# A change to a kernel

A Trainium2 kernel in Tile. Each change is traced through the code before it is run; then its result is given, and at the end why.

## The inputs

From the reference program:

~~~python
D_MODEL = 1024
BATCH = 1
SEQ = 512
DEPTH = 2
N_BRANCH = 4
MIX_W = D_MODEL // N_BRANCH
HEAD_DIM = 64
CONV_A_K = 31
NA_HEADS = MIX_W // HEAD_DIM
NA_ROWS = 8
NA_COLS = 16
GRID_W = 64
DIL_HEADS = MIX_W // HEAD_DIM
DIL_PAIRS = ((128, 1), (512, 4), (2048, 16))
SWA_Q_HEADS = MIX_W // HEAD_DIM
SWA_KV_HEADS = SWA_Q_HEADS // 2
SWA_WINDOW = 128
Q_BLOCK = 128
ROPE_THETA = 500000.0
ROPE_DIMS = HEAD_DIM // 4
D_FF = 2816
FFN_CONV_K = 3
EPS = 1e-6
NEG_INF = -1e30
IN_SIZES = (
    N_BRANCH * D_MODEL,
    2 * MIX_W,
    3 * NA_HEADS * HEAD_DIM,
    3 * DIL_HEADS * HEAD_DIM,
    SWA_Q_HEADS * HEAD_DIM,
    2 * SWA_KV_HEADS * HEAD_DIM,
)
N_IN = sum(IN_SIZES)
IN_SPLITS = [int(s) for s in np.cumsum(IN_SIZES)[:-1]]
kernel_name = 'hybrid_gated_parallel_encoder'
_drawn_inputs = setup_inputs
def setup_inputs(seed: int = 0) -> dict:
    key = jax.random.key(seed)
    ks = jax.random.split(key, 24)
    f32 = jnp.float32
    def nrm(k, shape, scale):
        return jax.random.normal(k, shape, f32) * scale
    def gain(k, shape):
        return 1.0 + 0.02 * jax.random.normal(k, shape, f32)
    return {
        'x': nrm(ks[0], (BATCH, SEQ, D_MODEL), 1.0),
        'g_mix': gain(ks[1], (DEPTH, D_MODEL)),
        'w_in': nrm(ks[2], (DEPTH, D_MODEL, N_IN), D_MODEL ** -0.5),
        'gate_b': nrm(ks[3], (DEPTH, N_BRANCH, D_MODEL), 0.01),
        'a_conv_w': nrm(ks[4], (DEPTH, CONV_A_K, MIX_W), CONV_A_K ** -0.5),
        'a_conv_b': nrm(ks[5], (DEPTH, MIX_W), 0.01),
        'a_ln_g': gain(ks[6], (DEPTH, MIX_W)),
        'a_ln_b': nrm(ks[7], (DEPTH, MIX_W), 0.01),
        'na_qn': gain(ks[8], (DEPTH, HEAD_DIM)),
        'na_kn': gain(ks[9], (DEPTH, HEAD_DIM)),
        'na_rpb': nrm(ks[10], (DEPTH, NA_HEADS, 2 * NA_ROWS - 1, 2 * NA_COLS - 1), 0.1),
        'dil_qn': gain(ks[11], (DEPTH, HEAD_DIM)),
        'dil_kn': gain(ks[12], (DEPTH, HEAD_DIM)),
        'swa_qn': gain(ks[13], (DEPTH, HEAD_DIM)),
        'swa_kn': gain(ks[14], (DEPTH, HEAD_DIM)),
        'swa_sink': nrm(ks[15], (DEPTH, SWA_Q_HEADS), 1.0),
        'w_branch': nrm(ks[16], (DEPTH, N_BRANCH, MIX_W, D_MODEL), MIX_W ** -0.5),
        'w_out': nrm(ks[17], (DEPTH, D_MODEL, D_MODEL), D_MODEL ** -0.5),
        'g_ffn': gain(ks[18], (DEPTH, D_MODEL)),
        'w_up': nrm(ks[19], (DEPTH, D_MODEL, 2 * D_FF), D_MODEL ** -0.5),
        'ffn_conv_w': nrm(ks[20], (DEPTH, FFN_CONV_K, 2 * D_FF), FFN_CONV_K ** -0.5),
        'ffn_conv_b': nrm(ks[21], (DEPTH, 2 * D_FF), 0.01),
        'w_down': nrm(ks[22], (DEPTH, D_FF, D_MODEL), D_FF ** -0.5),
    }
def setup_inputs(seed=0):
    import zlib
    import numpy as np
    out = dict(_drawn_inputs(seed))
    spreads = {}
    factors = {'g_mix': 4.214,
     'gate_b': 8.0,
     'a_conv_b': 5.786,
     'a_ln_g': 4.534,
     'a_ln_b': 8.0,
     'na_qn': 8.0,
     'na_kn': 8.0,
     'na_rpb': 5.194,
     'dil_qn': 8.0,
     'dil_kn': 8.0,
     'swa_qn': 8.0,
     'swa_kn': 8.0,
     'swa_sink': 8.0,
     'g_ffn': 2.801,
     'ffn_conv_b': 5.59}
    for name, (base, spread) in spreads.items():
        noise = np.random.default_rng([zlib.crc32(name.encode()), seed]).standard_normal(out[name].shape)
        drawn = base * np.exp(spread * noise) if base else spread * noise
        out[name] = __import__('jax').numpy.asarray(drawn.astype(out[name].dtype))
    for name, factor in factors.items():
        out[name] = (out[name] * factor).astype(out[name].dtype)
    return out
~~~

## The kernel

This version passes the check below.

~~~python
from contextlib import ExitStack
from itertools import chain
import numpy as np
import concourse.bass as bass
from concourse import mybir
F32 = mybir.dt.float32
F32R = mybir.dt.float32r
I32 = mybir.dt.int32
AF = mybir.ActivationFunctionType
ALU = mybir.AluOpType
AX = mybir.AxisListType
PSUM = bass.MemoryType.PSUM
P = 128
L = 2
D = 1024
S = 512
KT = D // P
NB = S // P
DFF = 2816
NF = DFF // P
EPS = 1e-6
BIG = 1e30
EB = 4
CONV_STEP = 3
_PAR = {}
_npar = 0
for _n, _w in (('g_mix', 8), ('g_ffn', 8), ('gate_b', 32), ('a_conv_w', 62), ('a_conv_b', 2), ('ln_g', 2),
               ('ln_b', 2), ('ffn_conv_w', 132), ('ffn_conv_b', 44), ('qkg', 6), ('ropeg', 64), ('sink', 4)):
    _PAR[_n] = _npar
    _npar += _w
NPAR = _npar
C_ID, C_ONE, C_DIL, C_SWA, C_COS, C_SIN = 0, 128, 256, 1152, 1536, 1600
NCST = 1664
ORDER = (1, 2, 0, 3)
COL_A, COL_NA, COL_DIL, COL_SWA = 4096, 4608, 5376, 6144
def weight_units():
    units = []
    for k in range(0, 8, 2):
        units.append(('in_t', (COL_NA, 512, k, 2), 1024))
    for j in range(2):
        units.append(('in_d', COL_NA + 512 + j * P, 1024))
    for j in (2, 0, 3, 1):
        units.append(('in_d', COL_A + j * P, 1024))
    for k in range(0, 8, 2):
        units.append(('in_t', (COL_DIL, 512, k, 2), 1024))
    for k in range(0, 8, 4):
        units.append(('in_t', (COL_DIL + 512, 256, k, 4), 1024))
    for n in ORDER:
        for d in range(8):
            units.append(('in_d', n * D + d * P, 1024))
            if d in (1, 4):
                units.append(('branch', (n, d // 4), 1024))
        if n == ORDER[0]:
            for k in range(0, 8, 2):
                units.append(('in_t', (COL_SWA, 512, k, 2), 1024))
    for d in range(8):
        units.append(('out', d, 1024))
    for i in range(NF):
        units.append(('up', i * P, 1024))
        units.append(('up', DFF + i * P, 1024))
    for m in range(8):
        for k0, kn in ((0, 8), (8, 7), (15, 7)):
            units.append(('down', (m, k0, kn), kn * P))
    return units
UNITS = weight_units()
WLEN = sum(u[2] for u in UNITS) * P
def pack_weights(w_in, w_branch, w_out, w_up, w_down):
    out = np.empty((L, WLEN), np.float32)
    for l in range(L):
        off = 0
        for kind, a, n in UNITS:
            dst = out[l, off:off + n * P]
            off += n * P
            if kind == 'in_t':
                c, w, k0, kn = a
                src = w_in[l][k0 * P:(k0 + kn) * P, c:c + w].reshape(kn, P, w).transpose(1, 0, 2)
            elif kind == 'branch':
                b, h = a
                src = w_branch[l][b].reshape(2, P, 8, P)[:, :, 4 * h:4 * h + 4].transpose(1, 2, 0, 3)
            elif kind == 'down':
                m, k0, kn = a
                src = w_down[l][k0 * P:(k0 + kn) * P, m * P:(m + 1) * P].reshape(kn, P, P).transpose(1, 0, 2)
            else:
                w, c = {'in_d': (w_in, a), 'up': (w_up, a), 'out': (w_out, 0 if kind != 'out' else a * P)}[kind]
                src = w[l][:, c:c + P].reshape(8, P, P).transpose(1, 0, 2)
            dst.reshape(src.shape)[...] = src
    return out
def pack_params(i):
    out = np.empty((L, P, NPAR), np.float32)
    def put(l, name, arr):
        out[l, :, _PAR[name]:_PAR[name] + arr.shape[1]] = arr
    for l in range(L):
        put(l, 'g_mix', i['g_mix'][l].reshape(8, P).T)
        put(l, 'g_ffn', i['g_ffn'][l].reshape(8, P).T)
        put(l, 'gate_b', i['gate_b'][l].reshape(32, P).T)
        put(l, 'a_conv_w', i['a_conv_w'][l].reshape(31, 2, P).transpose(2, 1, 0).reshape(P, 62))
        put(l, 'a_conv_b', i['a_conv_b'][l].reshape(2, P).T)
        put(l, 'ln_g', i['a_ln_g'][l].reshape(2, P).T)
        put(l, 'ln_b', i['a_ln_b'][l].reshape(2, P).T)
        put(l, 'ffn_conv_w', i['ffn_conv_w'][l].reshape(3, 44, P).transpose(2, 1, 0).reshape(P, 132))
        put(l, 'ffn_conv_b', i['ffn_conv_b'][l].reshape(44, P).T)
        cols, rope = [], []
        for name in ('na_qn', 'na_kn', 'dil_qn', 'dil_kn', 'swa_qn', 'swa_kn'):
            g = i[name][l]
            if not name.startswith('na'):
                rope.append(g[:16])
                g = np.concatenate([np.ones(16, np.float32), g[16:]])
            cols.append(np.concatenate([g, g]))
        put(l, 'qkg', np.stack(cols, 1))
        put(l, 'ropeg', np.broadcast_to(np.concatenate(rope), (P, 64)))
        put(l, 'sink', np.broadcast_to(i['swa_sink'][l], (P, 4)))
    return out
def na_tables(rpb):
    c_of = np.arange(S) // 8
    r_of = np.arange(S) % 8
    parts = []
    pad = np.concatenate([rpb.reshape(L, 4, -1), np.full((L, 4, 1), -BIG, np.float32)], -1)
    for blk, k0, k1 in ((1, 0, 384), (0, 0, 256), (3, 256, 512)):
        q = blk * P + np.arange(P)
        k = np.arange(k0, k1)
        cq, rq, ck, rk = c_of[q][:, None], r_of[q][:, None], c_of[k][None], r_of[k][None]
        cs = np.clip(cq - 8, 0, 48)
        ok = (ck >= cs) & (ck < cs + 16)
        idx = np.where(ok, (rk - rq + 7) * 31 + np.where(ok, ck - cq + 15, 0), 15 * 31)
        parts.append(pad[:, :, idx])
    return np.ascontiguousarray(np.concatenate(parts, -1), np.float32)
def constants():
    c = np.zeros((P, NCST), np.float32)
    c[:, C_ID:C_ID + P] = np.eye(P)
    c[:, C_ONE:C_ONE + P] = 1.0
    p = np.arange(P)[:, None]
    d = np.arange(896)[None] - p - 384
    cnt = (np.abs(d) <= 64).astype(int) + ((d % 4 == 0) & (np.abs(d) <= 256)) + (d % 16 == 0)
    c[:, C_DIL:C_DIL + 896] = np.where(cnt > 0, np.log(np.maximum(cnt, 1)), -BIG)
    d = np.arange(384)[None] - P - p
    c[:, C_SWA:C_SWA + 384] = np.where(np.abs(d) <= 128, 0.0, -BIG)
    inv = np.power(500000.0, -(np.arange(0, 16, 2) / 16.0)).astype(np.float32)
    ang = (np.arange(S, dtype=np.float32)[:, None] * inv[None]).astype(np.float32).astype(np.float64)
    cos, sin = np.cos(ang), np.sin(ang)
    c[:, C_COS:C_COS + 64] = np.concatenate([cos, cos], 1).reshape(NB, P, 16).transpose(1, 0, 2).reshape(P, 64)
    c[:, C_SIN:C_SIN + 64] = np.concatenate([sin, -sin], 1).reshape(NB, P, 16).transpose(1, 0, 2).reshape(P, 64)
    return c
class Trunk:
    LOOK = 2
    def __init__(self, nc, tc, xT, W, PAR, TB, CST, out):
        self.nc, self.tc = nc, tc
        self.xT, self.W, self.PAR, self.TB, self.CST, self.out = xT, W, PAR, TB, CST, out
    def weights(self, upto, ahead=3000, parts=1):
        nc = self.nc
        while self.w_emitted < min(upto, len(self.w_list)):
            l, off, n = self.w_list[self.w_emitted]
            with self.tc.high_priority(offset=ahead):
                raw = self.wpool.tile([P, 1024], F32, name="w_raw", tag="w_raw", bufs=2)
                hi = self.wpool.tile([P, 1024], F32R, name="w_hi", tag="w_hi", bufs=3)
                lo = self.wpool.tile([P, 1024], F32R, name="w_lo", tag="w_lo", bufs=3)
                src = self.W[l, off:off + n * P].rearrange("(p c) -> p c", p=P)
                for i in range(parts):
                    s = slice(i * n // parts, (i + 1) * n // parts)
                    nc.sync.dma_start(raw[:, s], src[:, s])
                for i in range(parts):
                    s = slice(i * n // parts, (i + 1) * n // parts)
                    nc.scalar.activation(hi[:, s], raw[:, s], AF.Copy)
                    nc.vector.tensor_tensor(lo[:, s], raw[:, s], hi[:, s].bitcast(F32), ALU.subtract)
            self.w_ready.append((hi, lo))
            self.w_emitted += 1
    def unit(self):
        self.weights(self.w_used + self.LOOK)
        self.w_used += 1
        return self.w_ready.pop(0)
    def mm(self):
        return self.psum.tile([P, 512], F32, name="mm", tag="mm", bufs=4)
    def aux(self):
        return self.psum.tile([P, 512], F32, name="aux", tag="aux", bufs=4)
    def prod(self, ps, wh, wl, xh, xl, start, stop):
        mm = self.nc.tensor.matmul
        mm(ps, lhsT=wh, rhs=xh, start=start, stop=False)
        mm(ps, lhsT=wh, rhs=xl, start=False, stop=False)
        self.last_mm = mm(ps, lhsT=wl, rhs=xh, start=False, stop=stop)
    def after_mm(self, ins):
        info = mybir.DependencyInfo(mybir.DependencyClass.NoSync, mybir.DependencyReason.SCHED_ONLY)
        self.tc.add_manual_dep(ins.ins, self.last_mm.ins.name, info, reason="pace")
    def block(self, ps):
        hi, lo = self.unit()
        for k in range(KT):
            s = slice(k * P, (k + 1) * P)
            self.prod(ps, hi[:, s], lo[:, s], self.Xh[k], self.Xl[k], k == 0, k == KT - 1)
    def rsqrt(self, pool, x, shape, y):
        v = self.nc.vector
        ii = pool.tile(shape, I32, name="rs_i", tag="rs_i", bufs=2)
        q = pool.tile(shape, F32, name="rs_q", tag="rs_q", bufs=2)
        v.tensor_single_scalar(ii, x.bitcast(I32), 1, ALU.logical_shift_right)
        v.tensor_scalar(y.bitcast(I32), ii, -1.0, float(0x5f3759df), ALU.mult, ALU.add)
        for _ in range(3):
            v.scalar_tensor_tensor(q, y, -0.5, y, ALU.mult, ALU.mult)
            v.tensor_tensor(q, q, x, ALU.mult)
            v.scalar_tensor_tensor(y, q, 1.5, y, ALU.add, ALU.mult)
    def par(self, name, i, rows=slice(None)):
        c = _PAR[name] + i
        return self.prm[rows, c:c + 1]
    def start_norm(self, g):
        self.norm_g = g
        self.sqacc = self.norm.tile([P, S], F32, name="sqacc", tag="RB", bufs=1)
        self.Xh, self.Xl = [], []
    def norm_tile(self, d, xn, pool):
        nc = self.nc
        g = self.par(self.norm_g, d)
        xh = self.xpool.tile([P, S], F32R, name=f"xh{d}", tag=f"xh{d}", bufs=1)
        xl = self.xpool.tile([P, S], F32R, name=f"xl{d}", tag=f"xl{d}", bufs=1)
        nc.scalar.activation(xh, xn, AF.Copy, scale=g)
        nc.vector.scalar_tensor_tensor(xl, xn, g, xh.bitcast(F32), ALU.mult, ALU.subtract)
        self.Xh.append(xh)
        self.Xl.append(xl)
        if d == 0:
            nc.scalar.activation(self.sqacc, xn, AF.Square)
        else:
            sq = pool.tile([P, S], F32, name="sq", tag="sq", bufs=2)
            nc.scalar.activation(sq, xn, AF.Square)
            nc.vector.tensor_tensor(self.sqacc, self.sqacc, sq, ALU.add)
    def finish_norm(self, delay):
        nc = self.nc
        sqacc = self.sqacc
        self.rstd = self.norm.tile([P, NB], F32, name="rstd", tag="rstd", bufs=2)
        rstd = self.rstd
        def work():
            for _ in range(delay):
                yield
            ps = self.aux()
            for b in range(NB):
                nc.tensor.matmul(ps[:, b:b + 1], lhsT=sqacc[:, b * P:(b + 1) * P],
                                 rhs=self.cst[:, C_ONE:C_ONE + 1], start=True, stop=True)
            v = self.norm.tile([P, NB], F32, name="ms", tag="ms", bufs=2)
            nc.vector.tensor_scalar(v, ps[:, 0:NB], 1.0 / D, EPS, ALU.mult, ALU.add)
            self.rsqrt(self.norm, v, [P, NB], rstd)
            dg = self.scratch()
            for b in range(NB):
                nc.vector.tensor_scalar(dg[:, b * P:(b + 1) * P], self.cst[:, C_ID:C_ID + P], rstd[:, b:b + 1], None, ALU.mult)
            yield
            ps = self.aux()
            nc.tensor.matmul(ps, lhsT=self.cst[:, C_ONE:C_ONE + P], rhs=dg, start=True, stop=True)
            self.RB = self.norm.tile([P, S], F32, name="RB", tag="RB", bufs=1)
            nc.scalar.activation(self.RB, ps, AF.Copy)
            yield
        self.side.append(work())
    def glu(self):
        nc = self.nc
        for j in range(2):
            u = self.gp.tile([P, 542], F32, name="cv", tag="cv", bufs=4)
            nc.gpsimd.memset(u[:, 0:15], 0.0)
            nc.gpsimd.memset(u[:, 527:542], 0.0)
            ps = self.mm()
            self.block(ps)
            self.tick()
            t = self.gp.tile([P, S], F32, name="t1", tag="t1", bufs=2)
            nc.vector.tensor_tensor(t, ps, self.RB, ALU.mult)
            th = self.gp.tile([P, S], F32, name="th", tag="th", bufs=2)
            nc.scalar.activation(th, t, AF.Tanh, scale=0.5)
            ps = self.mm()
            self.block(ps)
            self.tick()
            a = self.gp.tile([P, S], F32, name="t1", tag="t1", bufs=2)
            nc.vector.scalar_tensor_tensor(a, ps, 0.5, self.RB, ALU.mult, ALU.mult)
            nc.vector.scalar_tensor_tensor(u[:, 15:527], th, 1.0, a, ALU.add, ALU.mult)
            self.glu_u.append(u)
    def conv(self):
        nc = self.nc
        v = nc.vector
        accs = []
        for j in range(2):
            u = self.glu_u[j]
            acc = self.gp.tile([P, 542], F32, name="cv", tag="cv", bufs=4)[:, :S]
            w = lambda t: self.par('a_conv_w', j * 31 + t)
            v.tensor_scalar(acc, u[:, 0:S], w(0), self.par('a_conv_b', j), ALU.mult, ALU.add)
            for t in range(1, 31):
                self.after_mm(v.scalar_tensor_tensor(acc, u[:, t:t + S], w(t), acc, ALU.mult, ALU.add))
                if t % CONV_STEP == 0:
                    yield
            accs.append(acc)
        mv = self.norm.tile([P, NB, 2], F32, name="mv", tag="mv", bufs=1)
        st = self.norm.tile([P, NB, 6], F32, name="bst", tag="bst", bufs=1)
        pss = []
        for h in range(2):
            ps = self.aux()
            for b in range(2):
                for j in range(2):
                    tb = 2 * h + b
                    nc.tensor.transpose(out=ps[:, (b * 2 + j) * P:(b * 2 + j + 1) * P],
                                        in_=accs[j][:, tb * P:(tb + 1) * P], identity=self.ident)
            for b in range(2):
                v.bn_stats(st[:, 2 * h + b, :], ps[:, b * 256:(b + 1) * 256])
                v.bn_aggr(mv[:, 2 * h + b, :], st[:, 2 * h + b, :])
            pss.append(ps)
        ve = self.norm.tile([P, NB], F32, name="ms", tag="ms", bufs=2)
        v.tensor_scalar(ve, mv[:, :, 1], 1.0, EPS, ALU.mult, ALU.add)
        r = self.norm.tile([P, NB], F32, name="rln", tag="rln", bufs=1)
        self.rsqrt(self.norm, ve, [P, NB], r)
        uns = []
        for h in range(2):
            un = self.gp.tile([P, 542], F32, name="cv", tag="cv", bufs=4)
            for b in range(2):
                tb = 2 * h + b
                v.tensor_scalar(un[:, b * 256:(b + 1) * 256], pss[h][:, b * 256:(b + 1) * 256], mv[:, tb, 0:1],
                                r[:, tb:tb + 1], ALU.subtract, ALU.mult)
            uns.append(un)
        yield
        yh, yl = self.y_tiles()
        for j in range(2):
            ps = self.aux()
            for tb in range(NB):
                nc.tensor.transpose(out=ps[:, tb * P:(tb + 1) * P],
                                    in_=uns[tb // 2][:, (tb % 2) * 256 + j * P:(tb % 2) * 256 + (j + 1) * P],
                                    identity=self.ident)
            z = self.gp.tile([P, 542], F32, name="cv", tag="cv", bufs=4)
            nc.scalar.activation(z[:, :S], ps, AF.Identity, scale=self.par('ln_g', j), bias=self.par('ln_b', j))
            th = self.gp.tile([P, S], F32, name="th", tag="th", bufs=2)
            nc.scalar.activation(th, z[:, :S], AF.Tanh, scale=0.5)
            v.scalar_tensor_tensor(z[:, :S], th, 1.0, z[:, :S], ALU.add, ALU.mult)
            nc.scalar.activation(yh[:, j, :], z[:, :S], AF.Copy, scale=0.5)
            v.scalar_tensor_tensor(yl[:, j, :], z[:, :S], 0.5, yh[:, j, :].bitcast(F32), ALU.mult, ALU.subtract)
            yield
        self.Y[0] = (yh, yl)
    def y_tiles(self):
        return [self.gp.tile([P, 2, S], F32R, name=n, tag=n, bufs=2) for n in ("yh", "yl")]
    def token_major(self, width, units, kk):
        pss = [self.mm() for _ in range(NB)]
        for u in range(units):
            hi, lo = self.unit()
            for j in range(kk):
                k = u * kk + j
                s = slice(j * width, (j + 1) * width)
                for b in range(NB):
                    t = slice(b * P, (b + 1) * P)
                    mm = self.nc.tensor.matmul
                    mm(pss[b][:, :width], lhsT=self.Xh[k][:, t], rhs=hi[:, s], start=k == 0, stop=False)
                    mm(pss[b][:, :width], lhsT=self.Xh[k][:, t], rhs=lo[:, s], start=False, stop=False)
                    self.last_mm = mm(pss[b][:, :width], lhsT=self.Xl[k][:, t], rhs=hi[:, s], start=False,
                                      stop=k == KT - 1)
            self.tick()
        return pss
    def qk_stats(self, Q, nq, nk, rope):
        nc = self.nc
        v = nc.vector
        H = nq + nk
        ss = self.ap.tile([P, NB, 8], F32, name="ss", tag="ss", bufs=2)
        for b in range(NB):
            sq = self.ap.tile([P, S], F32, name="sqq", tag="e", bufs=EB)
            nc.scalar.activation(sq[:, :H * 64], Q[b][:, :H * 64], AF.Square)
            v.tensor_reduce(ss[:, b, :H], sq[:, :H * 64].rearrange("p (h e) -> p h e", e=64), AX.X, ALU.add)
        v.tensor_scalar(ss[:, :, :H], ss[:, :, :H], 1.0 / 64, EPS, ALU.mult, ALU.add)
        rn = self.rsqrt8(ss, H)
        Qv = [q[:, :H * 64].rearrange("p (h e) -> p h e", e=64) for q in Q]
        if rope is not None:
            g = nc.gpsimd
            for b in range(NB):
                A = self.ap.tile([P, 8, 16], F32, name="rA", tag="rA", bufs=1)
                B = self.ap.tile([P, 8, 16], F32, name="rB", tag="rB", bufs=1)
                for t, h0, h1 in ((rope, 0, nq), (rope + 1, nq, H)):
                    x = Qv[b][:, h0:h1, 0:16]
                    c = self.rope_c[t][:, b, :].unsqueeze(1).broadcast_to([P, h1 - h0, 16])
                    s = self.rope_s[t][:, b, :].unsqueeze(1).broadcast_to([P, h1 - h0, 16])
                    g.tensor_tensor(A[:, h0:h1], x, c, ALU.mult)
                    g.tensor_tensor(B[:, h0:h1], x, s, ALU.mult)
                g.tensor_tensor(Qv[b][:, :, 0:8], A[:, :H, 0:8], B[:, :H, 8:16], ALU.add)
                g.tensor_tensor(Qv[b][:, :, 8:16], A[:, :H, 8:16], B[:, :H, 0:8], ALU.add)
        for b in range(NB):
            v.tensor_tensor(Qv[b], Qv[b], rn[:, b, :H].unsqueeze(2).broadcast_to([P, H, 64]), ALU.mult)
        return Q, Qv
    def qk_norm(self, Q, Qv, nq, nk, gcol):
        nc = self.nc
        v = nc.vector
        H = nq + nk
        perm = gcol == 0
        QS = self.ap.tile([P, 4, S], F32R, name="QS", tag="QS", bufs=1)
        KH = self.ap.tile([P, 4, S], F32R, name="KH", tag="KH", bufs=1)
        KL = self.ap.tile([P, 4, S], F32R, name="KL", tag="KL", bufs=1)
        self.qk = (QS, KH, KL)
        gq, gk = self.qg[:, gcol:gcol + 1], self.qg[:, gcol + 1:gcol + 2]
        def at(t, rows, hs, b):
            if perm:
                return t.rearrange("p h (c r) -> p h r c", r=8)[rows, hs, 2 * b:2 * b + 2]
            return t[rows, hs, b * P:(b + 1) * P]
        def src(ps, rows, n):
            if perm:
                return ps[rows, :n * P].rearrange("p (h r c) -> p h r c", r=2, c=64)
            return ps[rows, :n * P].rearrange("p (h t) -> p h t", t=P)
        def lo(dst, drows, s_, g, hi, hrows, heads, b):
            if perm:
                for n, h in enumerate(heads):
                    v.scalar_tensor_tensor(at(dst, drows, h, b), s_[:, n], g, at(hi, hrows, h, b).bitcast(F32),
                                           ALU.mult, ALU.subtract)
            else:
                hs = slice(heads.start, heads.stop, heads.step)
                v.scalar_tensor_tensor(at(dst, drows, hs, b), s_, g, at(hi, hrows, hs, b).bitcast(F32), ALU.mult,
                                       ALU.subtract)
        top, bot, full = slice(0, 64), slice(64, 128), slice(0, 128)
        for b in range(NB):
            k2 = self.ap.tile([P, 4, 2, 64], F32, name="k2", tag="e", bufs=EB)
            nc.scalar.activation(k2[:, :nk], Qv[b][:, nq:H, :].unsqueeze(2).broadcast_to([P, nk, 2, 64]), AF.Copy)
            ps = self.aux()
            for j in range(nq // 2):
                nc.tensor.transpose(out=ps[:, j * P:(j + 1) * P], in_=Q[b][:, j * P:(j + 1) * P],
                                    identity=self.ident)
            for e, (rows, oth) in enumerate(((top, bot), (bot, top))):
                hs = slice(e, nq, 2)
                s_ = src(ps, rows, nq // 2)
                nc.scalar.activation(at(QS, rows, hs, b), s_, AF.Copy, scale=gq[rows])
                lo(QS, oth, s_, gq[rows], QS, rows, range(e, nq, 2), b)
            ps = self.aux()
            for j in range(nk):
                nc.tensor.transpose(out=ps[:, j * P:(j + 1) * P], in_=k2[:, j].rearrange("p c e -> p (c e)"),
                                    identity=self.ident)
            hs = slice(0, nk)
            s_ = src(ps, full, nk)
            nc.scalar.activation(at(KH, full, hs, b), s_, AF.Copy, scale=gk)
            lo(KL, full, s_, gk, KH, full, range(nk), b)
            if b % 2 == 1:
                yield
    def rsqrt8(self, ss, H):
        x = ss[:, :, :H]
        v = self.nc.vector
        y = self.ap.tile([P, NB, 8], F32, name="r8_y", tag="r8_y", bufs=2)
        q = self.ap.tile([P, NB, 8], F32, name="r8_q", tag="r8_q", bufs=1)
        yy, q = y[:, :, :H], q[:, :, :H]
        ii = q.bitcast(I32)
        v.tensor_single_scalar(ii, x.bitcast(I32), 1, ALU.logical_shift_right)
        v.tensor_scalar(yy.bitcast(I32), ii, -1.0, float(0x5f3759df), ALU.mult, ALU.add)
        for _ in range(3):
            v.scalar_tensor_tensor(q, yy, -0.5, yy, ALU.mult, ALU.mult)
            v.tensor_tensor(q, q, x, ALU.mult)
            v.scalar_tensor_tensor(yy, q, 1.5, yy, ALU.add, ALU.mult)
        return y
    def new_Q(self):
        return [self.ap.tile([P, S], F32, name="Q", tag="Q", bufs=5) for _ in range(NB)]
    def new_V(self):
        return self.ap.tile([P, NB, 4, P], F32R, name="V", tag="V", bufs=2)
    def evac_v(self, V, b, ps, nh):
        nc = self.nc
        s = self.rstd[:, b:b + 1]
        src = ps.rearrange("p (h e) -> p h e", e=64)
        nc.scalar.activation(V[:, b, :nh, 0:64], src, AF.Copy, scale=s)
        nc.vector.scalar_tensor_tensor(V[:, b, :nh, 64:128], src, s, V[:, b, :nh, 0:64].bitcast(F32), ALU.mult,
                                       ALU.subtract)
    def project_na(self):
        nc = self.nc
        Q = self.new_Q()
        pss = self.token_major(512, 4, 2)
        for b in range(NB):
            nc.scalar.activation(Q[b], pss[b], AF.Copy, scale=self.rstd[:, b:b + 1])
        QN = self.qk_stats(Q, 4, 4, None)
        V = self.new_V()
        vds = []
        for j in range(2):
            ps = self.mm()
            self.block(ps)
            vd = self.ap.tile([P, S], F32, name="vd", tag="e", bufs=EB)
            nc.vector.tensor_tensor(vd.rearrange("p (c r) -> p r c", r=8), ps.rearrange("p (r c) -> p r c", r=8),
                                    self.RB.rearrange("p (r c) -> p r c", r=8), ALU.mult)
            vds.append(vd)
        for h in range(2):
            ps = self.aux()
            for b in range(2):
                for j in range(2):
                    nc.tensor.transpose(out=ps[:, (2 * b + j) * P:(2 * b + j + 1) * P],
                                        in_=vds[j][:, (2 * h + b) * P:(2 * h + b + 1) * P], identity=self.ident)
            src = ps.rearrange("p (b h e) -> p b h e", b=2, e=64)
            nc.scalar.activation(V[:, 2 * h:2 * h + 2, :, 0:64], src, AF.Copy)
            nc.vector.tensor_tensor(V[:, 2 * h:2 * h + 2, :, 64:128], src,
                                    V[:, 2 * h:2 * h + 2, :, 0:64].bitcast(F32), ALU.subtract)
        return QN, V
    def project_dil(self):
        nc = self.nc
        Q = self.new_Q()
        pss = self.token_major(512, 4, 2)
        for b in range(NB):
            nc.scalar.activation(Q[b], pss[b], AF.Copy, scale=self.rstd[:, b:b + 1])
        QN = self.qk_stats(Q, 4, 4, 0)
        V = self.new_V()
        pss = self.token_major(256, 2, 4)
        for b in range(NB):
            self.evac_v(V, b, pss[b][:, :256], 4)
        return QN, V
    def project_swa(self):
        nc = self.nc
        Q = self.new_Q()
        V = self.new_V()
        pss = self.token_major(512, 4, 2)
        for b in range(NB):
            nc.scalar.activation(Q[b][:, :384], pss[b][:, :384], AF.Copy, scale=self.rstd[:, b:b + 1])
            self.evac_v(V, b, pss[b][:, 384:512], 2)
        QN = self.qk_stats(Q, 4, 2, 2)
        return QN, V
    def attention(self, l, kind, V, yi):
        nc = self.nc
        v = nc.vector
        QS, KH, KL = self.qk
        yh, yl = self.y_tiles()
        half = lambda e: slice(64 * e, 64 * e + 64)
        blocks = lambda i: (0, 4) if kind == 'dil' else (max(0, i - 1), min(4, i + 2))
        tabs, yfs = {}, {}
        def scores(h, hf):
            hk = h // 2 if kind == 'swa' else h
            if kind == 'na' and hf == 0:
                tab = self.ap.tile([P, 896], F32, name="tab", tag="tab", bufs=1)
                nc.sync.dma_start(tab, self.TB[l, h])
                tabs[h] = tab
            es = []
            for u in range(2):
                i = 2 * hf + u
                k0, k1 = blocks(i)
                n = (k1 - k0) * P
                ps = self.aux()
                q = QS[:, h, i * P:(i + 1) * P]
                nc.tensor.matmul(ps[:, :n], lhsT=q, rhs=KH[:, hk, k0 * P:k1 * P], start=True, stop=False)
                nc.tensor.matmul(ps[:, :n], lhsT=q, rhs=KL[:, hk, k0 * P:k1 * P], start=False, stop=True)
                if kind == 'na':
                    o = {0: 384, 3: 640}.get(i, 0)
                    bias = tabs[h][:, o:o + n]
                elif kind == 'dil':
                    bias = self.cst[:, C_DIL + 384 - P * i:C_DIL + 896 - P * i]
                else:
                    o = C_SWA + (P if i == 0 else 0)
                    bias = self.cst[:, o:o + n]
                e = self.ap.tile([P, S], F32, name="e", tag="e", bufs=EB)
                mx = self.ap.tile([P, 1], F32, name="mx", tag="rl", bufs=4)
                nm = self.ap.tile([P, 1], F32, name="nm", tag="nm", bufs=4)
                init = self.par('sink', h) if kind == 'swa' else -3e38
                v.tensor_tensor_reduce(out=e[:, :n], in0=ps[:, :n], in1=bias, scale=1.0, scalar=init,
                                       op0=ALU.add, op1=ALU.max, accum_out=mx)
                nc.scalar.activation(nm, mx, AF.Copy, scale=-1.0)
                ls = self.ap.tile([P, 1], F32, name="ls", tag="ls", bufs=4)
                nc.scalar.activation(e[:, :n], e[:, :n], AF.Exp, bias=nm, accum_out=ls)
                if kind == 'swa':
                    sk = self.ap.tile([P, 1], F32, name="sk", tag="sk", bufs=4)
                    nc.scalar.activation(sk, self.par('sink', h), AF.Exp, bias=nm)
                    v.tensor_tensor(ls, ls, sk, ALU.add)
                rl = self.ap.tile([P, 1], F32, name="rl", tag="rl", bufs=4)
                v.reciprocal(rl, ls)
                nc.scalar.activation(e[:, :n], e[:, :n], AF.Copy, scale=rl)
                es.append(e)
            return es
        def transposes(h, hf, es):
            K0 = 0 if kind == 'dil' else hf
            pth = self.ap.tile([P, 4, 256], F32R, name="pth", tag="pth", bufs=2)
            ptl = self.ap.tile([P, 4, 256], F32R, name="ptl", tag="ptl", bufs=2)
            if kind != 'dil':
                z = (2, slice(0, P)) if hf == 0 else (0, slice(P, 256))
                nc.gpsimd.memset(pth[:, z[0], z[1]].bitcast(F32), 0.0)
                nc.gpsimd.memset(ptl[:, z[0], z[1]].bitcast(F32), 0.0)
            for u in range(2):
                k0, k1 = blocks(2 * hf + u)
                n = (k1 - k0) * P
                ps = self.aux()
                for kb in range(k1 - k0):
                    nc.tensor.transpose(out=ps[:, kb * P:(kb + 1) * P], in_=es[u][:, kb * P:(kb + 1) * P],
                                        identity=self.ident)
                src = ps[:, :n].rearrange("p (k q) -> p k q", q=P)
                ks = slice(k0 - K0, k1 - K0)
                qs = slice(u * P, (u + 1) * P)
                nc.scalar.activation(pth[:, ks, qs], src, AF.Copy)
                v.tensor_tensor(ptl[:, ks, qs], src, pth[:, ks, qs].bitcast(F32), ALU.subtract)
            return pth, ptl
        def values(h, hf, pt):
            hk = h // 2 if kind == 'swa' else h
            K0, nk = (0, 4) if kind == 'dil' else (hf, 3)
            po = self.aux()
            for kb in range(nk):
                vs = V[:, K0 + kb, hk, :]
                nc.tensor.matmul(po[:, :256], lhsT=vs, rhs=pt[0][:, kb, :], start=kb == 0, stop=False)
                nc.tensor.matmul(po[:, :256], lhsT=vs, rhs=pt[1][:, kb, :], start=False, stop=kb == nk - 1)
            if h % 2 == 0 and hf == 0:
                yfs[h // 2] = self.ap.tile([P, S], F32, name="yf", tag="yf", bufs=1)
            yf = yfs[h // 2]
            tmp = self.ap.tile([64, 256], F32, name="ytmp", tag="ytmp", bufs=1)
            nc.scalar.activation(tmp, po[64:128, :256], AF.Copy)
            v.tensor_tensor(yf[half(h % 2), hf * 256:(hf + 1) * 256], po[0:64, :256], tmp, ALU.add)
            if h % 2 == 1 and hf == 1:
                j = h // 2
                s_, oh, ol = yf, yh[:, j, :], yl[:, j, :]
                if kind == 'na':
                    s_ = yf.rearrange("p (c r) -> p r c", r=8)
                    oh, ol = (t.rearrange("p (r c) -> p r c", r=8) for t in (oh, ol))
                nc.scalar.activation(oh, s_, AF.Copy)
                v.tensor_tensor(ol, s_, oh.bitcast(F32), ALU.subtract)
        items = [(h, hf) for h in range(4) for hf in range(2)]
        es, pt = {}, {}
        for t in range(len(items) + 2):
            if t >= 2:
                values(*items[t - 2], pt.pop(t - 2))
            if 1 <= t <= len(items):
                pt[t - 1] = transposes(*items[t - 1], es.pop(t - 1))
            if t < len(items):
                es[t] = scores(*items[t])
            if t == len(items) + 1:
                self.Y[yi] = (yh, yl)
            yield 'free' if t == len(items) - 1 else None
    def gates(self, n):
        nc = self.nc
        v = nc.vector
        ths = []
        for d in range(8):
            ps = self.mm()
            self.block(ps)
            t1 = self.gp.tile([P, S], F32, name="t1", tag="t1", bufs=2)
            v.tensor_tensor(t1, ps, self.RB, ALU.mult)
            th = self.gp.tile([P, S], F32, name="th", tag="th", bufs=2)
            nc.scalar.activation(th, t1, AF.Tanh, scale=0.5, bias=self.gbh[:, n * 8 + d:n * 8 + d + 1])
            ths.append(th)
            self.tick()
            if d in (1, 4):
                bu = self.unit()
            for e in {0: (), 1: (0, 1)}.get(d, (d,)):
                self.branch(n, e, bu, ths[e])
    def branch(self, n, d, bu, th):
        nc = self.nc
        v = nc.vector
        yh, yl = self.Y[n]
        ps = self.mm()
        for k in range(2):
            s = slice(((d % 4) * 2 + k) * P, ((d % 4) * 2 + k + 1) * P)
            self.prod(ps, bu[0][:, s], bu[1][:, s], yh[:, k, :], yl[:, k, :], k == 0, k == 1)
        if n == ORDER[0]:
            m = self.gp.tile([P, S], F32, name="mx", tag="mx", bufs=8)
            self.mixed.append(m)
            v.scalar_tensor_tensor(m, th, 1.0, ps, ALU.add, ALU.mult)
            return
        m = self.mixed[d]
        t = self.gp.tile([P, S], F32, name="t1", tag="t1", bufs=2)
        v.scalar_tensor_tensor(t, th, 1.0, ps, ALU.add, ALU.mult)
        nc.gpsimd.tensor_tensor(m, m, t, ALU.add)
        if n == ORDER[3]:
            mh = self.op.tile([P, S], F32R, name=f"mh{d}", tag=f"mh{d}", bufs=1)
            ml = self.op.tile([P, S], F32R, name=f"ml{d}", tag=f"ml{d}", bufs=1)
            nc.scalar.activation(mh, m, AF.Copy, scale=0.5)
            v.scalar_tensor_tensor(ml, m, 0.5, mh.bitcast(F32), ALU.mult, ALU.subtract)
            self.MH.append((mh, ml))
    def tick(self):
        for g in list(self.side):
            r = next(g, 'end')
            if r == 'end':
                self.side.remove(g)
            if r in ('end', 'free') and g is self.head:
                self.head = None
                self.activate()
        return bool(self.side)
    def activate(self):
        if self.head is None and self.waiting:
            self.head = self.waiting.pop(0)
            self.side.append(self.head)
    def queue(self, g):
        self.waiting.append(g)
        self.activate()
    def finish(self, g):
        while g in self.side or g in self.waiting:
            self.tick()
    def update(self, d, ps, pool, last):
        nc = self.nc
        xr = pool.tile([P, S], F32, name="xr", tag="xr", bufs=2)
        nc.sync.dma_start(xr, self.xres[d])
        xn = pool.tile([P, S], F32, name="xn", tag="xn", bufs=2)
        nc.vector.tensor_tensor(xn, ps, xr, ALU.add)
        if last:
            nc.sync.dma_start(self.out[d], xn)
        else:
            nc.sync.dma_start(self.xnew[d], xn)
            self.norm_tile(d, xn, pool)
    def new_res(self):
        return [self.dram.tile([P, S], F32, name=f"res{d}", tag=f"res{d}", bufs=2) for d in range(KT)]
    def ffn(self):
        nc = self.nc
        v = nc.vector
        U = []
        for i in range(4):
            u = self.fp.tile([P, 514], F32, name=f"U{i}", tag=f"U{i}", bufs=1)
            nc.gpsimd.memset(u[:, 0:1], 0.0)
            nc.gpsimd.memset(u[:, 513:514], 0.0)
            U.append(u)
        F = []
        for i in range(NF):
            ys, pss = [], []
            for s in range(2):
                pss.append(self.mm())
                self.block(pss[s])
                self.tick()
            for s in range(2):
                c = i + s * NF
                ps = pss[s]
                u = U[(2 * i + s) % 4]
                v.tensor_tensor(u[:, 1:513], ps, self.RB, ALU.mult)
                y = self.fp.tile([P, S], F32, name=f"cy{s}", tag=f"cy{s}", bufs=2)
                w = lambda t: self.par('ffn_conv_w', c * 3 + t)
                nc.scalar.activation(y, u[:, 1:513], AF.Identity, scale=w(1), bias=self.par('ffn_conv_b', c))
                v.scalar_tensor_tensor(y, u[:, 0:512], w(0), y, ALU.mult, ALU.add)
                v.scalar_tensor_tensor(y, u[:, 2:514], w(2), y, ALU.mult, ALU.add)
                ys.append(y)
                if s == 0:
                    th = self.fp.tile([P, S], F32, name="fth", tag="fth", bufs=2)
                    nc.scalar.activation(th, y, AF.Tanh, scale=0.5)
                    v.scalar_tensor_tensor(y, th, 1.0, y, ALU.add, ALU.mult)
            f = ys[1]
            v.tensor_tensor(f, f, ys[0], ALU.mult)
            fh = self.fp.tile([P, S], F32R, name=f"fh{i}", tag=f"fh{i}", bufs=1)
            fl = self.fp.tile([P, S], F32R, name=f"fl{i}", tag=f"fl{i}", bufs=1)
            nc.scalar.activation(fh, f, AF.Copy, scale=0.5)
            v.scalar_tensor_tensor(fl, f, 0.5, fh.bitcast(F32), ALU.mult, ALU.subtract)
            F.append((fh, fl))
        return F
    def run(self):
        nc, tc = self.nc, self.tc
        with ExitStack() as st:
            pool = lambda name, **k: st.enter_context(tc.tile_pool(name=name, bufs=1, **k))
            self.const = pool("const")
            self.xpool = pool("xparts")
            self.wpool = pool("weights")
            self.norm = pool("norm")
            self.psum = pool("psum", space=PSUM)
            self.dram = pool("dram", space=bass.MemoryType.DRAM)
            self.w_list = []
            for l in range(L):
                off = 0
                for _, _, n in UNITS:
                    self.w_list.append((l, off, n))
                    off += n * P
            self.w_emitted = self.w_used = 0
            self.w_ready = []
            self.side, self.waiting, self.head = [], [], None
            self.cst = self.const.tile([P, NCST], F32, name="cst", tag="cst", bufs=1)
            self.ident = self.cst[:, C_ID:C_ID + P]
            self.prm = self.const.tile([P, NPAR], F32, name="prm", tag="prm", bufs=1)
            warm = self.const.tile([P, 1], F32, name="warm", tag="warm", bufs=1)
            nc.vector.memset(warm, 0.0)
            nc.scalar.activation(warm, warm, AF.Exp)
            nc.sync.dma_start(self.prm[:, 0:16], self.PAR[0][:, 0:16])
            with tc.tile_pool(name="first", bufs=1, reuse_waits="tile") as first:
                self.start_norm('g_mix')
                for d in range(KT):
                    xn = first.tile([P, S], F32, name="xn", tag="xn", bufs=8)
                    nc.sync.dma_start(xn, self.xT[d])
                    if d == 0:
                        self.weights(1, 0, 2)
                    self.norm_tile(d, xn, first)
                    if d in (1, 3):
                        self.weights(2 + d // 2, 0)
                    if d == 2:
                        nc.sync.dma_start(self.prm[:, 16:], self.PAR[0][:, 16:])
                nc.sync.dma_start(self.cst, self.CST)
                self.finish_norm(2)
            self.xres = [self.xT[d] for d in range(KT)]
            for l in range(L):
                self.layer(l)
    def load_prm(self, l):
        self.prm = self.const.tile([P, NPAR], F32, name="prm", tag="prm", bufs=1)
        self.nc.sync.dma_start(self.prm, self.PAR[l])
    def layer(self, l):
        tc = self.tc
        last = l == L - 1
        self.derive_params()
        self.Y, self.mixed, self.MH, self.glu_u = [None] * 4, [], [], []
        with tc.tile_pool(name="gate", bufs=1, reuse_waits="tile") as self.gp:
            with tc.tile_pool(name="attn", bufs=1, reuse_waits="tile") as self.ap:
                self.scratch = lambda: self.gp.tile([P, S], F32, name="dg", tag="t1", bufs=2)
                Q, V = self.project_na()
                na = chain(self.qk_norm(*Q, 4, 4, 0), self.attention(l, 'na', V, 1))
                self.queue(na)
                self.glu()
                conv = self.conv()
                self.side.append(conv)
                Q, V = self.project_dil()
                dil = chain(self.qk_norm(*Q, 4, 4, 2), self.attention(l, 'dil', V, 2))
                self.queue(dil)
                self.gates(1)
                Q, V = self.project_swa()
                swa = chain(self.qk_norm(*Q, 4, 2, 4), self.attention(l, 'swa', V, 3))
                self.queue(swa)
                self.gates(2)
                self.gates(0)
                self.finish(swa)
            with tc.tile_pool(name="outp", bufs=1, reuse_waits="tile") as self.op:
                self.gates(3)
                self.xnew = self.new_res()
                self.start_norm('g_ffn')
                for d in range(KT):
                    ps = self.mm()
                    hi, lo = self.unit()
                    for k in range(KT):
                        s = slice(k * P, (k + 1) * P)
                        self.prod(ps, hi[:, s], lo[:, s], self.MH[k][0], self.MH[k][1], k == 0, k == KT - 1)
                    self.update(d, ps, self.op, False)
                self.xres = self.xnew
                self.finish_norm(0)
        with tc.tile_pool(name="ffn", bufs=1, reuse_waits="tile") as self.fp:
            self.scratch = lambda: self.fp.tile([P, S], F32, name="dg", tag="cy0", bufs=2)
            F = self.ffn()
            if not last:
                self.load_prm(l + 1)
                self.xnew = self.new_res()
                self.start_norm('g_mix')
            for m in range(KT):
                ps = self.mm()
                for k0, kn in ((0, 8), (8, 7), (15, 7)):
                    hi, lo = self.unit()
                    for j in range(kn):
                        k = k0 + j
                        s = slice(j * P, (j + 1) * P)
                        self.prod(ps, hi[:, s], lo[:, s], F[k][0], F[k][1], k == 0, k == NF - 1)
                self.update(m, ps, self.fp, last)
            if not last:
                self.xres = self.xnew
                self.finish_norm(2)
    def derive_params(self):
        nc = self.nc
        gb = self.const.tile([P, 32], F32, name="gbh", tag="gbh", bufs=2)
        o = _PAR['gate_b']
        nc.vector.tensor_scalar(gb, self.prm[:, o:o + 32], 0.5, None, ALU.mult)
        self.gbh = gb
        o = _PAR['qkg']
        qg = self.const.tile([P, 6], F32, name="qg", tag="qg", bufs=2)
        for t in range(6):
            nc.vector.tensor_scalar(qg[:, t:t + 1], self.prm[:, o + t:o + t + 1], 0.125 if t % 2 == 0 else 1.0,
                                    None, ALU.mult)
        self.qg = qg
        o = _PAR['ropeg']
        self.rope_c, self.rope_s = [], []
        for t in range(4):
            g = self.prm[:, o + 16 * t:o + 16 * t + 16].unsqueeze(1).broadcast_to([P, NB, 16])
            for c0, lst, nm in ((C_COS, self.rope_c, 'rc'), (C_SIN, self.rope_s, 'rs')):
                r = self.const.tile([P, NB, 16], F32, name=f"{nm}{t}", tag=f"{nm}{t}", bufs=1)
                nc.vector.tensor_tensor(r, self.cst[:, c0:c0 + 64].rearrange("p (b e) -> p b e", b=NB), g, ALU.mult)
                lst.append(r)
def kernel(**inputs):
    import concourse.bacc as _bacc
    import concourse.tile as _tile
    from concourse.bass_utils import run_bass_kernel_spmd as _run
    i = {k: np.asarray(a) for k, a in inputs.items()}
    arrays = {
        'xT': np.ascontiguousarray(i['x'][0].T.reshape(KT, P, S)),
        'W': pack_weights(i['w_in'], i['w_branch'], i['w_out'], i['w_up'], i['w_down']),
        'PAR': pack_params(i),
        'TB': na_tables(i['na_rpb']),
        'CST': constants(),
    }
    nc = _bacc.Bacc("TRN2", target_bir_lowering=False, num_devices=1)
    args = [nc.dram_tensor(k, a.shape, F32, kind="ExternalInput").ap() for k, a in arrays.items()]
    out = nc.dram_tensor("outT", (KT, P, S), F32, kind="ExternalOutput").ap()
    with _tile.TileContext(nc) as tc:
        Trunk(nc, tc, *args, out).run()
    r = _run(nc, [arrays], core_ids=[0])
    return np.ascontiguousarray(np.asarray(r.results[0]["outT"]).reshape(D, S).T).reshape(1, S, D)
~~~

## The check

Each version is built for the chip and then run in the instruction-level simulator with its race detector on. The run must end, and the outputs must be finite and agree with the reference within bounds. A version can fail by a data race, a semaphore race, a deadlock, NaN or inf, wrong values, a read of memory that it has not written, or a refusal by the build. The simulator fills memory that was never written with NaN and refuses most reads of bytes that still belong to an earlier tile. Tile gives a tile its slot at its first write; tiles of one tag take their slots in the order in which the code first writes them, while other ready work may be reordered; a deadlock over slots is found when the kernel is built. The race detector takes semaphore waits and drains, with what follows from them, as order. Queue order serves between TensorE's matmuls and transposes, except in the row-tile case below; on another engine it does not order a compute instruction's write after an earlier compute instruction's read, whatever the distance. It also counts as data races, when nothing orders them, two engines on one PSUM bank and 32-partition quadrant, reads included; two matmuls from different row tiles of one tiling mode into one bank and quadrant; and two Pool instructions in which different Q7 cores both read or both write the same 16 partitions, the cores being counted from each operand's start partition. A wait on an engine's compute instruction covers its earlier compute instructions. Most reads of SBUF or PSUM bytes last written under another tensor's name are refused, padding included.

## Change 1, to the kernel above

~~~diff
--- before.py
+++ after.py
@@ -29,8 +29,9 @@
     _PAR[_n] = _npar
     _npar += _w
 NPAR = _npar
-C_ID, C_ONE, C_DIL, C_SWA, C_COS, C_SIN = 0, 128, 256, 1152, 1536, 1600
-NCST = 1664
+C_ID, C_ONE, C_DIL, C_SWA, C_COS, C_SIN = 0, 128, 136, 1032, 1416, 1480
+NCST = 1544
+STEP = 8
 ORDER = (1, 2, 0, 3)
 COL_A, COL_NA, COL_DIL, COL_SWA = 4096, 4608, 5376, 6144
 def weight_units():
@@ -127,7 +128,7 @@
 def constants():
     c = np.zeros((P, NCST), np.float32)
     c[:, C_ID:C_ID + P] = np.eye(P)
-    c[:, C_ONE:C_ONE + P] = 1.0
+    c[:, C_ONE:C_ONE + 8] = 1.0
     p = np.arange(P)[:, None]
     d = np.arange(896)[None] - p - 384
     cnt = (np.abs(d) <= 64).astype(int) + ((d % 4 == 0) & (np.abs(d) <= 256)) + (d % 16 == 0)
@@ -151,8 +152,9 @@
             l, off, n = self.w_list[self.w_emitted]
             with self.tc.high_priority(offset=ahead):
                 raw = self.wpool.tile([P, 1024], F32, name="w_raw", tag="w_raw", bufs=2)
-                hi = self.wpool.tile([P, 1024], F32R, name="w_hi", tag="w_hi", bufs=3)
-                lo = self.wpool.tile([P, 1024], F32R, name="w_lo", tag="w_lo", bufs=3)
+                c = 'abc'[self.w_emitted % 3]
+                hi = self.wpool.tile([P, 1024 + STEP], F32R, name=f"wh{c}", tag=f"wh{c}", bufs=1)[:, :1024]
+                lo = self.wpool.tile([P, 1024 + STEP], F32R, name=f"wl{c}", tag=f"wl{c}", bufs=1)[:, :1024]
                 src = self.W[l, off:off + n * P].rearrange("(p c) -> p c", p=P)
                 for i in range(parts):
                     s = slice(i * n // parts, (i + 1) * n // parts)
@@ -204,8 +206,9 @@
     def norm_tile(self, d, xn, pool):
         nc = self.nc
         g = self.par(self.norm_g, d)
-        xh = self.xpool.tile([P, S], F32R, name=f"xh{d}", tag=f"xh{d}", bufs=1)
-        xl = self.xpool.tile([P, S], F32R, name=f"xl{d}", tag=f"xl{d}", bufs=1)
+        c = 'abcdefgh'[d]
+        xh = self.xpool.tile([P, S + STEP], F32R, name=f"xh{c}", tag=f"xh{d}", bufs=1)[:, :S]
+        xl = self.xpool.tile([P, S], F32R, name=f"xl{c}", tag=f"xl{d}", bufs=1)
         nc.scalar.activation(xh, xn, AF.Copy, scale=g)
         nc.vector.scalar_tensor_tensor(xl, xn, g, xh.bitcast(F32), ALU.mult, ALU.subtract)
         self.Xh.append(xh)
@@ -233,10 +236,12 @@
             self.rsqrt(self.norm, v, [P, NB], rstd)
             dg = self.scratch()
             for b in range(NB):
-                nc.vector.tensor_scalar(dg[:, b * P:(b + 1) * P], self.cst[:, C_ID:C_ID + P], rstd[:, b:b + 1], None, ALU.mult)
+                nc.vector.tensor_scalar(dg[:, b * P:(b + 1) * P], self.ident, 0.0, rstd[:, b:b + 1], ALU.mult, ALU.add)
             yield
             ps = self.aux()
-            nc.tensor.matmul(ps, lhsT=self.cst[:, C_ONE:C_ONE + P], rhs=dg, start=True, stop=True)
+            for b in range(NB):
+                t = slice(b * P, (b + 1) * P)
+                nc.tensor.matmul(ps[:, t], lhsT=dg[:, t], rhs=self.ident, start=True, stop=True)
             self.RB = self.norm.tile([P, S], F32, name="RB", tag="RB", bufs=1)
             nc.scalar.activation(self.RB, ps, AF.Copy)
             yield
~~~

### Trace

1. The hunks in diff order.
   - Constants: `C_ONE` narrows from 128 columns to 8. `C_DIL`, `C_SWA`, `C_COS`, `C_SIN` shift down by 120, `NCST` becomes 1544, and `STEP = 8` is new.
   - `constants()`: only 8 columns of ones are written.
   - `weights`: tags `w_hi` and `w_lo` with `bufs=3` become `wha/whb/whc` and `wla/wlb/wlc` with `bufs=1`, chosen by `self.w_emitted % 3`. Each tile is 1032 wide, sliced to 1024.
   - `norm_tile`: `xh` is 520 wide, sliced to 512. Names become letters and the tags stay `xh{d}` and `xl{d}`.
   - `finish_norm`: `dg` is filled with `ident * 0.0 + rstd`. One matmul of N=512 becomes four of N=128 into one `aux` bank.

2. Constant layout. The ranges are ID 0-128, ONE 128-136, DIL 136-1032 (896), SWA 1032-1416 (384), COS 1416-1480 and SIN 1480-1544. They abut without overlap and end at `NCST`. The dil bias for i=0 reads 136+384=520 to 1032; for i=3 it reads 136 to 648. The swa bias for i=0 starts at 1160 with n=256 and ends at 1416; i=1 starts at 1032 with n=384. All stay inside their tables. Does any reader still want 128 ones? The remaining use is `rhs=self.cst[:, C_ONE:C_ONE + 1]`, one column. Closed.

3. Space. `cst` loses 120*4 = 480 bytes per partition. The six weight slots gain 32 bytes each (192), and the eight `xh` tiles gain 32 each (256). The net is 32 bytes less.

4. Unwritten padding. Columns 1024:1032 and 512:520 are never written. Are they read? The slices `[:, :1024]` and `[:, :S]` are what goes into `w_ready` and `Xh`, so every consumer stays below the padding. A 7-block `down` unit writes 896 columns, and `for j in range(kn)` with kn=7 reads 896. Closed.

5. The norm broadcast. `nc.vector.tensor_scalar(dg[...], self.ident, 0.0, rstd[:, b:b + 1], ALU.mult, ALU.add)` gives dg[k, m] = rstd[k] for every m. It takes one immediate and one fp32 `[P,1]` pointer scalar, all in SBUF. The matmul gives out[m, n] = sum_k dg[k, m] * I[k, n] = rstd[n], the same value on every partition, which is what `RB` needs. Do the four `start=True` matmuls in one bank damage each other? The Trainium skill's PSUM page says that the first matmul of a group clears bits, not data, over the 2 KiB bank. Each quarter is a complete single-matmul group on disjoint columns, so no later accumulation depends on cleared bits. `self.ident` is set in `run` before any `finish_norm`, and the `cst` DMA is traced before the first one. Closed.

6. Names. The `xh`/`xl` tiles keep one tag per d and one name per tag. Each weight tag has its own name as well. No slot is shared between two names here. Closed.

7. Weight slot rotation. Formerly three slots shared one tag, so unit u+3 could take whichever slot was free. Now unit u+3 must take exactly the slot of unit u. Is any unit still needed when unit u+3 has to be read? `unit()` runs `self.weights(self.w_used + self.LOOK)`, so popping unit u emits up to u+1. `block` reads its unit at once, and so do `token_major`, the output loop and the down loop. There unit u has no readers left in the code once u+1 is popped. Those close.

8. The exception is `gates`, which holds `bu`. The unit list for one n is d0, d1, branch0, d2, d3, d4, branch1, d5, d6, d7. Let branch0 be index B.
   - At d=1, `bu = self.unit()` takes B, used for e=0 and 1.
   - At d=2, `block` pops B+1 and `branch` e=2 reads B.
   - At d=3, `block` pops B+2 and emits B+3, whose slot is B's. `branch` e=3 reads B for the last time. That branch needs nothing from B+3, so B is released and B+3 is filled before the d=4 block. Slower, but it closes.

9. The second half of the same loop. Let x = B+4 be branch1, popped at d=4 and read for e=4, 5, 6, 7 by `{0: (), 1: (0, 1)}.get(d, (d,))`.
   - d=5: `block` reads x+1; `branch` e=5 reads x.
   - d=6: `block` reads x+2, and popping it emits x+3. `branch` e=6 reads x.
   - d=7: `block` reads x+3, then `branch` e=7 reads x.

   (x+3) % 3 equals x % 3, so x+3 has the same `wh` and `wl` tags as x, each with one slot. The first write of x+3, `nc.scalar.activation(hi[:, s], raw[:, s], AF.Copy)`, needs x released, hence its last readers done: the matmuls of `branch` e=7.

10. Can those matmuls go ahead of the d=7 block? Their weights x and the `Y[n]` parts do not depend on that block, so reordering deserves a test. Their output is `ps = self.mm()`, tag `mm`, and the d=7 block's output is an earlier tile of the same tag. Tiles of one tag are first written in code order. So the branch's `ps` gets its slot only after the block's `ps` has had its first write, and that write is the matmul that reads `hi` of x+3.

    The cycle is: fill of x+3 waits for the release of x; that release waits for the `branch` e=7 matmuls; these wait for the first write of the d=7 block's `mm` tile; that waits for the fill of x+3. Four `mm` banks do not help, since the order of first writes is the obstacle. `high_priority` changes only preference, not readiness.

11. Did the earlier form escape this? With `bufs=3` on one tag, x holds one slot while x+1 has been released after the d=5 block. The fill of x+3 then takes that free slot, and the cycle does not form. The difference lies exactly in pinning units to slots modulo three.

12. Is it data dependent or rare? `gates(1)` in layer 0 meets it at d=7, statically, and every later `gates` call has the same spacing. Nothing before it in the code has a unit outliving three pops.

13. Weighing: constants, padding, names and the norm broadcast all hold. The pinned weight slots give a closed wait cycle on any schedule, first in `gates(1)`, and a slot deadlock is found while the kernel is built. The forecast is a deadlock at build, before any value is computed.

Verdict before the run: it deadlocks (chance of passing: 3 in 100).

### Result

The version deadlocked.

~~~text
DeadlockException: Deadlock detected!
Tile prm_6486 (needed by I-6487, InstDMACopy from kernel.py::756) is waiting for a slot of tag 'prm' (without tag= or offset=, a tile's tag is its name) of pool 'const' (bufs=1); all of that tag's slots are held by prm_73.
Tile whb_2007 (needed by I-2010, InstActivation from kernel.py::164) is waiting for a slot of tag 'whb' (without tag= or offset=, a tile's tag is its name) of pool 'weights' (bufs=1); all of that tag's slots are held by whb_1796.
Tile w_raw_2393 (needed by I-2396, InstDMACopy from kernel.py::161) is waiting for a slot of tag 'w_raw' (without tag= or offset=, a tile's tag is its name) of pool 'weights' (bufs=2); all of that tag's slots are held by w_raw_2006, w_raw_2306.
Tile pth_3130 (needed by I-3132, InstMemset from kernel.py::551) is waiting for a slot of tag 'pth' (without tag= or offset=, a tile's tag is its name) of pool 'attn' (bufs=2); all of that tag's slots are held by pth_2907, pth_3022.
Tile ptl_3131 (needed by I-3133, InstMemset from kernel.py::552) is waiting for a slot of tag 'ptl' (without tag= or offset=, a tile's tag is its name) of pool 'attn' (bufs=2); all of that tag's slots are held by ptl_2908, ptl_3023.
If the tiles on a line above must be live at the same time, raise bufs= for their tag or give some of them another tag.
  line 848, in kernel: with _tile.TileContext(nc) as tc:
~~~

## Trying a fix

Steps 9 and 10 found this fault. Unit 22, the second branch unit of `gates(1)`, has 22 % 3 = 1, hence tag `whb`: `whb_1796`. Unit 25 is `whb_2007`, waiting at line 164. Branch units need a tag that no block unit takes.

~~~diff
--- before.py
+++ after.py
@@ -153,5 +153,6 @@
             with self.tc.high_priority(offset=ahead):
                 raw = self.wpool.tile([P, 1024], F32, name="w_raw", tag="w_raw", bufs=2)
-                c = 'abc'[self.w_emitted % 3]
+                kinds = [u[0] for u in (UNITS * L)[:self.w_emitted + 1]]
+                c = 'c' if kinds[-1] == 'branch' else 'ab'[(len(kinds) - kinds.count('branch')) % 2]
                 hi = self.wpool.tile([P, 1024 + STEP], F32R, name=f"wh{c}", tag=f"wh{c}", bufs=1)[:, :1024]
                 lo = self.wpool.tile([P, 1024 + STEP], F32R, name=f"wl{c}", tag=f"wl{c}", bufs=1)[:, :1024]
~~~

Branch units keep `whc` and `wlc`; others alternate over a and b. In `gates`, the d=7 unit replaces d=5, whose readers precede it. Each branch unit's predecessor is fully read before it is popped. Unit 2, emitted during priming, waits only for unit 0, read first by `project_na`. Three tag pairs add no space; a fourth would need 8256 bytes. Remaining risk is a fault the deadlock hid, in the norm or the tables, which step 13 found sound. Chance of passing: 88 in 100.

The patched version passed the check.

The run confirms that the build ends and the check passes; the version was not run on a chip. The patch cures the fault, and gives up the rotation over three tags: block units alternate over two, leaving `whc` and `wlc` idle between branch units. "need a tag that no block unit takes" is too strong: three slots under one shared tag pass too. "waits only for unit 0" omits the `w_raw` slots. That `whb_1796` is unit 22 is a count, not printed.

## Why change 1 failed

The check states the deciding rule: tiles of one tag are first written in the order in which the code writes them. It holds for `mm`, so the `branch` e=7 matmuls cannot pass the d=7 `block`.

Before the change, `tag="w_hi"` and `tag="w_lo"` with `bufs=3` let unit 25 take whichever slot was free, such as the one that unit 23 gave up after its block.

On a chip. The build stops while the instructions are being ordered, so no program exists and nothing reaches a chip.

The trace in hindsight. The deciding work is in steps 9 and 10: x and x+3 share one slot, and the order of first writes of `mm` closes the cycle. Step 11 names the free slot that protected the earlier form. The patched version keeps `STEP`, the narrowed constants and the four-part norm broadcast, and it passes, which bears out the closings of steps 2, 4 and 5 for the check.

To carry over. When one rotating tag with several slots is split into single-slot tags chosen by index, find the tile that stays in use longest and count how many later tiles are needed before its last reader. Include the first-write order of the output tiles in that count.
